# A change to a kernel

A Trainium2 kernel in raw Bass. Each change is traced through the code before it is run; then its result is given, and at the end why.

## The inputs

From the reference program:

~~~python
D_MODEL = 1024
BATCH = 1
SEQ = 512
DEPTH = 2
DEC_BATCH = 8
DEC_SEQ = 1
PAST_LEN = 4096
PAGE_SIZE = 128
N_MEM = 256
E_SSM = D_MODEL // 2
SSM_GROUP = 16
N_SSM_GROUPS = E_SSM // SSM_GROUP
SSM_STATE = 64
DT_MIN = 1e-3
DT_MAX = 1e-1
E_CONV = D_MODEL // 2
CONV_WIDTH = 31
E_XATT = D_MODEL // 2
N_XHEADS = 4
XHEAD_DIM = E_XATT // N_XHEADS
EPS = 1e-6
IN_SIZES = (E_SSM, E_SSM, 2 * E_CONV, E_CONV, E_XATT, E_XATT, D_MODEL, D_MODEL, D_MODEL)
IN_TOTAL = int(sum(IN_SIZES))
IN_SPLITS = [int(v) for v in np.cumsum(IN_SIZES)[:-1]]
kernel_name = "s5_conformer_memxattn_gated_hybrid_step"
~~~

The reference program's inputs, by name, type and shape:

~~~text
x_prompt: float32 [1, 512, 1024]
x_sample: float32 [8, 1, 1024]
mem_prompt: float32 [1, 256, 1024]
state_ssm_re: float32 [2, 8, 32, 64]
state_ssm_im: float32 [2, 8, 32, 64]
state_conv: float32 [2, 8, 30, 512]
cache_mem_k: float32 [2, 8, 256, 4, 128]
cache_mem_v: float32 [2, 8, 256, 4, 128]
norm_g: float32 [2, 1024]
w_in: float32 [2, 1024, 6656]
ssm_a_re: float32 [2, 32, 64]
ssm_a_im: float32 [2, 32, 64]
ssm_log_dt: float32 [2, 32]
ssm_b_re: float32 [2, 32, 64, 16]
ssm_b_im: float32 [2, 32, 64, 16]
ssm_c_re: float32 [2, 32, 16, 64]
ssm_c_im: float32 [2, 32, 16, 64]
ssm_d: float32 [2, 512]
w_glu: float32 [2, 512, 512]
b_glu: float32 [2, 512]
w_br_ssm: float32 [2, 512, 1024]
conv_w: float32 [2, 31, 512]
conv_b: float32 [2, 512]
conv_ln_g: float32 [2, 512]
conv_ln_b: float32 [2, 512]
w_br_conv: float32 [2, 512, 1024]
mem_norm_g: float32 [2, 1024]
w_k: float32 [2, 1024, 512]
w_v: float32 [2, 1024, 512]
w_br_xatt: float32 [2, 512, 1024]
w_out: float32 [2, 1024, 1024]
final_norm_g: float32 [1024]
~~~

## The kernel

This version passes the check below. Parts that the changes do not touch are left out, as marked.

~~~python
from contextlib import ExitStack
import concourse.bass as bass
from concourse import mybir
F32 = mybir.dt.float32
F32R = mybir.dt.float32r
ALU = mybir.AluOpType
ACT = mybir.ActivationFunctionType
AX = mybir.AxisListType
P = 128
D = 1024
SEQ = 512
LAYERS = 2
NB = 8
MEM = 256
KT = D // P
E = 512
ET = E // P
HEADS = 4
G, H, S = 32, 16, 64
Q = G // 2
QH = Q // 2
T = 8
C = SEQ // T
TAPS = 31
HC = 4 * C + 4
EPS = 1e-6
SCALE = P ** -0.5
# ... lines 28 to 34 stand in the diff
PI_BELOW = 3.1415925
ROUND = 12582912.0
class Steps:
    def __init__(self, eng, sem):
        self.eng, self.sem, self.n = eng, sem, 0
    def run(self, ins, behind=0):
        self.n += 1
        ins.then_inc(self.sem, 1)
        if behind < self.n:
            self.eng.wait_ge(self.sem, self.n - behind)
# ... lines 45 to 47 left out
def build(nc, x_prompt, x_sample, mem_prompt, state_ssm_re, state_ssm_im, state_conv, cache_mem_k,
          cache_mem_v, norm_g, w_in, ssm_a_re, ssm_a_im, ssm_log_dt, ssm_b_re, ssm_b_im, ssm_c_re,
          ssm_c_im, ssm_d, w_glu, b_glu, w_br_ssm, conv_w, conv_b, conv_ln_g, conv_ln_b, w_br_conv,
          mem_norm_g, w_k, w_v, w_br_xatt, w_out, final_norm_g, y_prompt, y_sample, ssm_re_p, ssm_im_p,
          conv_p, mem_k_p, mem_v_p, ssm_re_s, ssm_im_s, conv_s):
    ctx = ExitStack()
    def sb(name, shape, dt=F32):
        return ctx.enter_context(nc.sbuf_tensor(name, shape, dt))
    def sem(name):
        return ctx.enter_context(nc.semaphore(name))
    with ctx:
        xT = sb("xT", [P, KT, 2, HC])
        h_hi = sb("h_hi", [P, KT, 2, HC], F32R)
        h_lo = sb("h_lo", [P, KT, 2, HC], F32R)
        w_hi = sb("w_hi", [P, 2, KT * P], F32R)
        w_lo = sb("w_lo", [P, 2, KT * P], F32R)
        w_st = sb("w_st", [P, 2, KT * P])
        wd_at = nc.sbuf_base
        w_dir = sb("w_dir", [P, 2, 12 * P])
        q = sb("q", [P, ET, 2, HC])
        sg = sb("sg", [P, 2, 2, HC])
# ... lines 69 to 71 left out
        vec = sb("vec", [P, 88])
# ... lines 73 to 79 left out
        s0 = sb("s0", [P, 2, NB, Q])
# ... lines 81 to 90 left out
        r_at = nc.sbuf_base
        rlen = 13312
        rreg = sb("rreg", [P, rlen])
        assert v_at == z_at + 4 * 12 * 2 * HC
        def at(base, off, limit, name, shape, dt=F32):
            n = 1
            for d in shape[1:]:
                n *= d
            assert off + n <= limit, (name, off + n, limit)
            return nc.alloc_sbuf_tensor_at(name, shape, dt, offset=base + 4 * off)
        def zr(name, off, shape):
            return at(z_at, off, 12 * 2 * HC, name, shape)
        def ur(name, off, shape):
            return at(u_at, off, ET * 2 * HC, name, shape)
        def rr(name, off, shape):
            return at(r_at, off, rlen, name, shape)
        z = zr("z", 0, [P, 3, ET, 2, HC])
        m_hi = at(z_at, 0, 10**6, "m_hi", [P, KT, 2, HC], F32R)
        m_lo = at(z_at, KT * 2 * HC, 10**6, "m_lo", [P, KT, 2, HC], F32R)
# ... lines 110 to 121 left out
        cT = zr("cT", 1536, [P, 2, Q, H])
# ... lines 123 to 125 left out
        xsrow = rr("xsrow", 6144, [NB, D])
        memn0 = rr("memn0", 7168, [P, KT, MEM])
        memn = rr("memn", 4224, [P, KT, MEM])
        memg = rr("memg", 6272, [P, KT, MEM])
        kb = rr("kb", 0, [P, 4, 2, E])
        ktok = rr("ktok", 4096, [P, 2, E])
        ps = rr("ps", 4096, [32, MEM])
        pm = zr("pm", 5216, [P, 2, NB, 32])
        qrow = zr("qrow", 4608, [NB, E])
        qs = zr("qs", 5120, [P, HEADS, NB])
        qk = zr("qk", 5152, [P, 2, E])
        sK = zr("sK", 6176, [P, 2, NB * HEADS])
        vtok = rr("vtok", 5120, [P, 2, E])
        kT = rr("kT", 6144, [P, HEADS, MEM])
        pr = rr("pr", 7168, [P, 2, HEADS, MEM])
        oxs = rr("oxs", 7168, [32, E])
        pT = rr("pT", 9216, [P, HEADS, 2, SEQ])
        sq = rr("sq", 0, [P, KT, 2, HC])
        ht = rr("ht", 9216, [P, 2, 2, HC])
        rs = rr("rs", 10256, [P, 2, HC])
        U = rr("U", 0, [P, Q, 2, UC])
        wl = rr("wl", 2560, [P, QH, 2, 2 * S])
        V = rr("V", 4608, [P, 2, QH, T + 1, H])
        Mt = rr("Mt", 6912, [P, G // 2, T * H])
# ... lines 150 to 168 stand in the diff
        acc_ps = [ctx.enter_context(nc.psum_tensor(f"acc{i}", [P, 2, 512], F32)) for i in range(2)]
        mp = ctx.enter_context(nc.psum_tensor("mp", [P, 4, 512], F32))
        u_dram = nc.dram_tensor("u_scratch", (E, 2, HC), F32).ap()
        y_dram = nc.dram_tensor("y_scratch", (E, 2, HC), F32).ap()
        k_dram = nc.dram_tensor("k_scratch", (G, H, T * H), F32).ap()
        m_dram = nc.dram_tensor("m_scratch", (P, KT * MEM), F32).ap()
        w_loaded = [sem(f"w_loaded{i}") for i in range(2)]
        w_staged_free = sem("w_staged_free")
# ... lines 177 to 179 left out
        dve_steps = sem("dve_steps")
        act_steps = sem("act_steps")
        loop_steps = sem("loop_steps")
        sm = {n: sem(n) for n in """
            x_in mem_in consts x_tr x_ev mem_sq mem_var mem_rt mem_nrm mem_tr mem_ev mem_out fin_used
            fin_var fin_rt fin_y fin_tr fin_ev fin_out0 fin_out1 fin_out2 fin_out3 fin_out_s""".split()}
        entered = {e: sem(f"entered_{e}") for e in ("sp", "pe")}
        per = """
            dt_in=16 dt_wide=1 p_in=176 c_in=128 b_in=64 s_in=32 mg_in=16 sq_done=8 sq_used=1 var_done=1
            rstd_done=1 ht_done=8 hhi_done=8 h_done=1 par_tr=1 par_ev=1 c_tr=1 c_ev=1 s0_tr=1 s0_ev=1 memg_done=1
            kv_used=6 kv_ev=2 kT_tr=1 kT_ev=1 kv_out=32 q_ev=4 dt_exp=1 sin_arg=1 par_act=1 sc_done=4
            nb_done=4 exp_done=4 p_norm=4 pT_tr=4 pT_ev=4 pv_done=1 pv_ev=1 kb_in0=64 kb_in1=64 kb_in2=64 kb_in3=64
            qs_done=1 qrow_tr=1 qrow_ev=1 bc_done=8 kq_done=8 scs_done=1 nbs_done=1 exps_done=1 ps_norm=1 psT_tr=1 pm_ev=1 pvs_done=8
            oxs_ev=1 oxT_tr=1 ox_done=1 u_ev=4 u_out=16 U_clear=1 U_in=192 val_ev=8 v_done=4 v_last_done=4
            wt_done=2 w_tr=2 wl_ev=2 s_done=2 s_free=2 V_done=2 k_done=2 k_free=2 k_ev=2 k_out=32 m_clear=1
# ... lines 195 to 202 stand in the diff
        def wait(eng, l, name, value):
# ... lines 204 to 214 stand in the diff
        assert n == UNITS
        for d in (use, unit):
            d["vb"] -= 4
        def acc(i):
            return cv[:, i, 0, :, 0:HC]
# ... lines 220 to 225 left out
        def _(sp):
            xp = x_prompt[0].rearrange("(c i s) d -> s c i d", s=2, i=4)
            for s in range(2):
# ... lines 229 to 237 stand in the diff
                wo = w_out[l].rearrange("(k p) c -> p k c", p=P)
                def section(name, pairs, cols, first=0, src=win):
                    sp.sem_inc(entered["sp"], 1)
                    with sp.Fori(first, first + pairs) as it:
                        for k, col in enumerate(cols):
                            ring_load(src[:, :, bass.ds(col(it), P)], k, l * UNITS + unit[name] + it * 2 + k)
                def straight(c0):
                    return [lambda it, k=k: (it * 2 + k) * P + c0 for k in range(2)]
# ... lines 246 to 254 left out
                for r0, n, src in rows:
                    sp.dma_start(prow[r0:r0 + n, :], src).then_inc(sm["p_in"], 16)
                sp.dma_start(cwrow[:, :], conv_w[l].rearrange("k (i c) -> (k i) c", c=P)).then_inc(sm["p_in"], 16)
                sp.dma_start(drow[:, :], ssm_d[l].rearrange("(q x) -> q x", x=2 * H)).then_inc(sm["p_in"], 16)
                def kv_load(i):
                    src = (w_k, w_v)[i // 4][l].rearrange("(k p) c -> p k c", p=P)
                    if i >= 2:
                        if i - 2 == 3:
                            wait(sp, l, "acc_ready0", 1)
                        else:
                            wait(sp, l, "kv_used", i - 1 - (i > 5))
                    sp.dma_start(w_dir[:, i % 2, 0:2 * E].rearrange("p (k c) -> p k c", c=E),
                                 src[:, 2 * (i % 4):2 * (i % 4) + 2, :]).then_inc(d_loaded[i % 2], 16)
# ... lines 268 to 279 left out
                for ri, src in enumerate((state_ssm_re, state_ssm_im)):
                    sp.dma_start(srow[:, ri, :], src[l].rearrange("b (q e) p -> (b q) (e p)", e=2)).then_inc(sm["s_in"], 16)
# ... lines 282 to 296 left out
                wait(sp, l, "acc_ready1", 1)
# ... lines 298 to 314 left out
                sp.sem_inc(entered["sp"], 1)
# ... lines 316 to 336 left out
                section("za", 2, straight(E))
                toeplitz(1)
                section("zb", 1, straight(4 * E))
                sp.dma_start(conv_s[l, :, 0:TAPS - 2, :], state_conv[l, :, 1:TAPS - 1, :]).then_inc(sm["vo_out"], 16)
# ... lines 341 to 350 left out
                sp.dma_start(u[:, :, :, :].rearrange("p i a c -> p i (a c)"), y_dram.rearrange("(i p) a c -> p i (a c)", p=P)).then_inc(sm["y_in"], 16)
                section("zb", 1, straight(4 * E), first=1)
                wait(sp, l, "acc_done", 4)
# ... lines 354 to 393 stand in the diff
                wait(sp, l, "vo_out", 48)
                sp.sem_inc(entered["sp"], 1)
            yp = y_prompt[0].rearrange("(c i s) d -> s i c d", s=2, i=4)
# ... lines 397 to 406 left out
        def _(pool):
# ... lines 408 to 412 left out
            pool.sem_inc(w_staged_free, 2)
            with pool.Fori(0, LAYERS) as l:
                def low(slot, n):
                    pool.wait_ge(w_hi_done, n + 1)
                    pool.tensor_tensor(w_lo[:, slot, :], w_st[:, slot, :], w_hi[:, slot, :].bitcast(F32),
                                       ALU.subtract).then_inc(w_staged_free, 1)
                def pairs(name, first, count):
                    with pool.Fori(first, first + count) as it:
                        for k in range(2):
                            low(k, l * UNITS + unit[name] + it * 2 + k)
                def glu_v(i):
                    wait(pool, l, "val_ev", 2 * i + 2)
                    for a in range(2):
                        blk = vx[:, bass.ds(i, 1), 8 + 4 * a:12 + 4 * a, 4:4 + C].rearrange("p i b c -> p (i b) c")
                        pool.tensor_tensor(blk, blk, sg[:, i % 2, a, 0:4 * C].rearrange("p (b c) -> p b c", c=C), ALU.mult)
                    s = v_s[:, i, :].rearrange("p (a c) -> p a c", a=2)
                    pool.tensor_tensor(s, s, sg[:, i % 2, :, 4 * C:HC], ALU.mult).then_inc(sm["v_done"], 1)
                    wait(pool, l, "v_done", i + 1)
                    pool.sem_inc(sm["sg_free"], 1)
                pairs("v", 0, 2)
                glu_v(0)
                pairs("q", 0, 1)
                glu_v(1)
                pairs("q", 1, 1)
                pairs("u", 0, 2)
                pairs("vb", 2, 2)
                glu_v(2)
                pairs("zx", 0, 1)
                glu_v(3)
# ... lines 442 to 448 stand in the diff
            def transpose(out, in_, n):
                return pe.transpose(out, in_, ident[0:n, 0:n])
            pe.wait_ge(sm["consts"], 3)
# ... lines 452 to 472 left out
            with pe.Fori(0, LAYERS) as l:
                def split_product(pair, use_n, slot, n, hi, lo, tiles_done=None):
                    pe.wait_ge(w_staged_free, n + 3)
                    wait(pe, l, f"acc_free{pair}", use_n + 1)
                    for k in range(KT):
                        if tiles_done and k >= KT - 2:
                            wait(pe, l, tiles_done, k + 1)
                        for p, (w, x) in enumerate(((w_hi, hi), (w_lo, hi), (w_hi, lo))):
                            for a in range(2):
                                last = pe.matmul(acc_ps[pair][:, a, 0:HC], w[:, slot, k * P:(k + 1) * P], x[:, k, a, :],
                                                 start=(k == 0 and p == 0), stop=(k == KT - 1 and p == 2))
                    last.then_inc(acc_ready[pair], 1)
                def in_section(name, first, pairs):
                    pe.sem_inc(entered["pe"], 1)
# ... lines 487 to 501 left out
                for i in range(8):
                    wait(pe, l, f"d_loaded{i % 2}", 16 * (i // 2 + 1))
                    if i % 4 == 0:
                        wait(pe, l, f"acc_free{i // 4}", 1)
# ... lines 506 to 510 left out
                    if i % 4 == 3:
                        last.then_inc(acc_ready[i // 4], 1)
# ... lines 513 to 518 left out
                last.then_inc(sm["s0_tr"], 1)
# ... lines 520 to 523 left out
                last.then_inc(sm["c_tr"], 1)
# ... lines 525 to 527 left out
                wait(pe, l, "c_ev", 1)
# ... lines 529 to 532 left out
                last.then_inc(sm["kT_tr"], 1)
                in_section("v", 1, 1)
                in_section("q", 0, 2)
                def scores(i):
                    if i < 2:
                        wait(pe, l, "q_ev", 4)
                        wait(pe, l, "kT_ev", 1)
                        wait(pe, l, "s0_ev", 1)
                        if i:
                            wait(pe, l, "qrow_ev", 1)
                            pe.sem_inc(entered["pe"], 1)
# ... lines 544 to 585 left out
                pe.sem_inc(entered["pe"], 1)
# ... lines 587 to 596 left out
                pe.sem_inc(entered["pe"], 1)
# ... lines 598 to 608 left out
                pe.sem_inc(entered["pe"], 1)
# ... lines 610 to 627 left out
                def lag_matrices(f):
                    wait(pe, l, "V_done", f + 1)
                    wait(pe, l, *(("ox_done", 1), ("s_free", 2))[f])
                    pe.sem_inc(entered["pe"], 1)
# ... lines 632 to 678 left out
                in_section("zb", 0, 1)
                wait(pe, l, "acc_done", ET)
                wait(pe, l, "vs_ev", 1)
                for i in range(ET):
                    for a in range(2):
                        last = pe.matmul(mp[:, a, 0:HC], ones[:, :], acc(i)[:, a, :], start=(i == 0), stop=(i == ET - 1))
                last.then_inc(sm["mean_done"], 1)
                in_section("zb", 1, 1)
# ... lines 687 to 692 left out
                for g in range(2):
                    wait(pe, l, f"d_loaded{g}", 80)
                    for j in range(2):
                        wait(pe, l, f"acc_free{j}", use["glu"] // 2 + g + 1)
                        for k in range(ET):
                            for a in range(2):
                                last = pe.matmul(acc_ps[j][:, a, 0:HC], w_dir[:, g, k * 2 * P + j * P:k * 2 * P + (j + 1) * P],
# ... lines 700 to 720 stand in the diff
                    for k in range(2):
                        split_product(k, it + use["out"] // 2, k, l * UNITS + unit["out"] + it * 2 + k, m_hi, m_lo, "m_done")
            for k in range(KT):
# ... lines 724 to 742 left out
        def _(act):
# ... lines 744 to 767 left out
            with act.Fori(0, LAYERS) as l:
                def high(slot, loads):
                    act.wait_ge(w_loaded[slot], loads * 16)
                    act.copy(w_hi[:, slot, :], w_st[:, slot, :]).then_inc(w_hi_done, 1)
                def section(name, first, pairs, evac, bump=None):
                    with act.Fori(first, first + pairs) as it:
                        for k in range(2):
                            wait(act, l, f"acc_ready{k}", it + use[name] // 2 + 1)
                            high(k, l * (UNITS // 2) + unit[name] // 2 + it + 2)
                            evac(it, k)
                high(0, l * (UNITS // 2) + 1)
                high(1, l * (UNITS // 2) + 1)
                wait(act, l, "var_done", 1)
                act.activation(rs[:, :, :], rs[:, :, :], ACT.Sqrt).then_inc(sm["rstd_done"], 1)
                for k in range(KT):
                    wait(act, l, "ht_done", k + 1)
                    act.copy(h_hi[:, k, :, :], ht[:, k % 2, :, :]).then_inc(sm["hhi_done"], 1)
                wait(act, l, "par_ev", 1)
                act.activation(tiny[:, 0, :], vec[:, 64:80], ACT.Exp).then_inc(sm["dt_exp"], 1)
# ... lines 787 to 789 left out
                wait(act, l, "acc_ready0", 1)
                act.copy(ktok[:, :, :], acc_ps[0][:, :, :]).then_inc(sm["kv_ev"], 1)
                wait(act, l, "kv_ev", 1)
                act.sem_inc(acc_free[0], 1)
                wait(act, l, "acc_ready1", 1)
# ... lines 795 to 802 stand in the diff
                    act.copy(tile(q, it * 2 + k), acc_ps[k][:, :, 0:HC]).then_inc(acc_free[k], 1)
                def to_v(i):
                    name = "v" if i < 2 else "vb"
                    base = l * (UNITS // 2) + unit[name] // 2 + i + 2
                    wait(act, l, "acc_ready0", use[name] // 2 + i + 1)
                    high(0, base)
                    wait(act, l, "sg_free", i + 1)
                    act.activation(sg[:, i % 2, :, :], acc_ps[0][:, :, 0:HC], ACT.Sigmoid).then_inc(sm["val_ev"], 1)
                    wait(act, l, "val_ev", 2 * i + 1)
                    act.sem_inc(acc_free[0], 1)
                    wait(act, l, "acc_ready1", use[name] // 2 + i + 1)
                    high(1, base)
                    for a in range(2):
                        act.copy(vx[:, i, 8 + 4 * a:12 + 4 * a, 4:4 + C], acc_ps[1][:, a, 0:4 * C].rearrange("p (b c) -> p b c", c=C))
                    act.copy(v_s[:, i, :].rearrange("p (a c) -> p a c", a=2), acc_ps[1][:, :, 4 * C:HC]).then_inc(sm["val_ev"], 1)
# ... lines 818 to 823 stand in the diff
                act.sem_inc(sm["q_ev"], 4)
                def exps(i):
                    wait(act, l, "nb_done", i + 1)
                    if i >= 2:
                        wait(act, l, "pT_tr", i - 1)
                    for hd in range(HEADS):
                        last = act.activation(pr[:, i % 2, hd, :], mp[:, 2 * (i % 2) + hd // 2, (hd % 2) * MEM:(hd % 2 + 1) * MEM],
                                              ACT.Exp, bias=stat[:, 16 + 4 * i + hd:17 + 4 * i + hd], scale=SCALE,
                                              accum_out=stat[:, 32 + 4 * i + hd:33 + 4 * i + hd])
                    last.then_inc(sm["exp_done"], 1)
                def keep_probabilities(i):
                    wait(act, l, "pT_tr", i + 1)
                    act.copy(pT[:, :, :, i * P:(i + 1) * P],
# ... lines 837 to 839 left out
                act.copy(qrow[:, :], mp[0:NB, 2, :]).then_inc(sm["qrow_ev"], 1)
                exps(0)
                exps(1)
                wait(act, l, "s0_ev", 1)
                wait(act, l, "par_ev", 1)
                def to_u(it, k):
                    act.copy(tile(u, it * 2 + k), acc_ps[k][:, :, 0:HC]).then_inc(acc_free[k], 1)
# ... lines 847 to 852 left out
                wait(act, l, "acc_free1", use["u"] // 2 + 3)
# ... lines 854 to 857 left out
                act.copy(g3(q), mp[:, :, :].rearrange("p h (a c) -> p h a c", a=2)).then_inc(sm["pv_ev"], 1)
# ... lines 859 to 863 left out
                def to_z(x):
                    def evac(it, k):
                        act.activation(tile(z[:, x, :, :, :], it * 2 + k), acc_ps[k][:, :, 0:HC], ACT.Silu).then_inc(acc_free[k], 1)
# ... lines 867 to 869 left out
                act.copy(oxs[:, :], mp[0:32, 2, :]).then_inc(sm["oxs_ev"], 1)
                def turned_inputs(f):
                    wait(act, l, "w_tr", f + 1)
                    for ri in range(2):
                        last = act.copy(wl[:, :, :, ri * S:(ri + 1) * S].rearrange("p q e s -> p (q e) s"),
# ... lines 875 to 884 left out
                section("zx", 1, 1, to_z(2))
# ... lines 886 to 888 left out
                section("za", 0, 2, to_z(0))
                gelu_outputs(1)
                section("zb", 0, 1, to_z(1))
                for i in range(ET):
                    wait(act, l, "cent_done", i + 1)
                    act.activation(lsq(i), acc(i), ACT.Square).then_inc(sm["lsq_done"], 1)
                section("zb", 1, 1, to_z(1))
                wait(act, l, "lvar_done", 1)
                act.activation(lst[:, :, :], lst[:, :, :], ACT.Sqrt).then_inc(sm["lrstd_done"], 1)
# ... lines 898 to 920 stand in the diff
                with act.Fori(0, 3) as it:
                    for k in range(2):
                        wait(act, l, f"acc_ready{k}", it + use["out"] // 2 + 1)
                        high(k, l * (UNITS // 2) + unit["out"] // 2 + it + 2)
# ... lines 925 to 929 left out
            for i in range(4):
# ... lines 931 to 933 left out
                act.copy(yrow[:, i % 2, :], mp[:, 2 * (i % 2):2 * (i % 2) + 2, :].rearrange("p b c -> p (b c)")).then_inc(sm["fin_ev"], 1)
            act.wait_ge(sm["fin_tr"], 5)
            act.copy(ysr[:, :], mp[0:NB, 0:2, :].rearrange("p b c -> p (b c)")).then_inc(sm["fin_ev"], 1)
        @block.vector
        def _(dve):
            steps = Steps(dve, dve_steps)
            run = steps.run
            def tt(out, a, b, op, behind=0):
                run(dve.tensor_tensor(out, a, b, op), behind)
# ... lines 943 to 946 left out
            def cmul(dr, di, xr, xi, yr, yi, a, b):
                tt(a, xr, yr, ALU.mult)
                tt(b, xi, yi, ALU.mult)
                tt(b, a, b, ALU.subtract)
                tt(a, xr, yi, ALU.mult)
                tt(di, xi, yr, ALU.mult)
                tt(di, a, di, ALU.add)
                run(dve.tensor_copy(dr, b))
            dve.wait_ge(sm["mem_sq"], 1)
            ts(stat[:, 6:8], stat[:, 0:2], 1.0 / D, EPS, ALU.mult, ALU.add)
# ... lines 957 to 961 left out
            dve.wait_ge(sm["consts"], 3)
            tt(eye2[:, :], ident[0:2 * H, 0:H], ident[0:2 * H, H:2 * H], ALU.add)
            steps.clear()
# ... lines 965 to 970 stand in the diff
                dve.tensor_copy(prow[64:80, :].rearrange("q (e p) -> q e p", e=2),
                                dtrow[64:80, :].unsqueeze(2).to_broadcast([16, 2, S])).then_inc(sm["dt_wide"], 1)
                wait(dve, l, "par_tr", 1)
                run(dve.tensor_copy(vec[:, :], mp[:, 2, 0:88]))
                run(dve.tensor_copy(cw[:, :], mp[:, 2, P:P + TAPS * ET]))
# ... lines 976 to 978 left out
                for k in range(KT):
                    run(dve.tensor_scalar(memg[:, k, :], memn[:, k, :], vec[:, 56 + k:57 + k], None, ALU.mult))
                dve.sem_inc(sm["memg_done"], 1)
                wait(dve, l, "sq_used", 1)
                ts(rs[:, :, :], mp[:, 0:2, 0:HC], 1.0 / D, EPS, ALU.mult, ALU.add)
                dve.reciprocal(rs[:, :, :], rs[:, :, :]).then_inc(sm["var_done"], 1)
                wait(dve, l, "rstd_done", 1)
                def h_low(k):
                    wait(dve, l, "hhi_done", k + 1)
                    run(dve.tensor_tensor(h_lo[:, k, :, :], ht[:, k % 2, :, :], h_hi[:, k, :, :].bitcast(F32), ALU.subtract))
                for k in range(KT):
                    if k >= 2:
                        h_low(k - 2)
                    stt(ht[:, k % 2, :, :], xT[:, k, :, :], vec[:, 48 + k:49 + k], rs[:, :, :], ALU.mult, ALU.mult)
                    dve.sem_inc(sm["ht_done"], 1)
# ... lines 994 to 1005 stand in the diff
                tt(tiny[:, 2, :], aim, tiny[:, 0, :], ALU.mult)
                ts(tiny[:, 4, :], tiny[:, 2, :], 1.0 / TWO_PI, ROUND, ALU.mult, ALU.add)
                run(dve.tensor_scalar(tiny[:, 4, :], tiny[:, 4, :], ROUND, None, ALU.subtract))
                stt(tiny[:, 5, :], tiny[:, 4, :], -PI2_HI, tiny[:, 2, :], ALU.mult, ALU.add)
                stt(tiny[:, 5, :], tiny[:, 4, :], -PI2_MID, tiny[:, 5, :], ALU.mult, ALU.add)
                stt(tiny[:, 5, :], tiny[:, 4, :], -PI2_LO, tiny[:, 5, :], ALU.mult, ALU.add)
# ... lines 1012 to 1014 left out
                run(dve.tensor_scalar(tiny[:, 6, :], tiny[:, 6, :], TWO_PI / 4, None, ALU.add))
# ... lines 1016 to 1023 left out
                tt(tiny[:, 5, :], tiny[:, 5, :], tiny[:, 6, :], ALU.add)
                run(dve.reciprocal(tiny[:, 5, :], tiny[:, 5, :]))
                run(dve.tensor_scalar(tiny[:, 6, :], pw[:, 0, :, 1], 1.0, None, ALU.subtract))
                tt(tiny[:, 7, :], tiny[:, 6, :], are, ALU.mult)
                tt(tiny[:, 8, :], pw[:, 1, :, 1], aim, ALU.mult)
                tt(tiny[:, 7, :], tiny[:, 7, :], tiny[:, 8, :], ALU.add)
                tt(tiny[:, 9, :], tiny[:, 7, :], tiny[:, 5, :], ALU.mult)
                tt(tiny[:, 7, :], pw[:, 1, :, 1], are, ALU.mult)
# ... lines 1032 to 1037 stand in the diff
                    cmul(pw[:, 0, :, lo + 1:2 * lo + 1], pw[:, 1, :, lo + 1:2 * lo + 1], pw[:, 0, :, 1:lo + 1], pw[:, 1, :, 1:lo + 1],
                         pw[:, 0, :, lo:lo + 1].to_broadcast([P, Q, lo]), pw[:, 1, :, lo:lo + 1].to_broadcast([P, Q, lo]), a, b)
                run(dve.tensor_copy(lv[:, 0, :, :], pw[:, :, :, T]))
                for k in range(5):
# ... lines 1042 to 1057 left out
                def convolution(i, part):
# ... lines 1059 to 1064 left out
                    for k in (range(TAPS // 2) if part == 0 else range(TAPS // 2, TAPS)):
                        src = vx[:, i, 8 - k % 8:16 - k % 8, 4 - k // 8:4 - k // 8 + C]
# ... lines 1067 to 1100 left out
                def input_matrices(f):
# ... lines 1102 to 1113 left out
                    tt(o[0], o[0], ta, ALU.subtract, behind=1)
                    tt(o[1], o[1], tb, ALU.add)
                    dve.sem_inc(sm["wt_done"], 1)
                def output_matrices(f):
# ... lines 1118 to 1121 left out
                    c = [cT[:, i, qs, :].unsqueeze(2).to_broadcast([P, QH, T + 1, H]) for i in range(2)]
# ... lines 1123 to 1126 left out
                    tt(V[:, 1], p[0], c[1], ALU.mult, behind=1)
                    tt(tb, p[1], c[0], ALU.mult, behind=2)
                    tt(V[:, 0], V[:, 0], ta, ALU.subtract, behind=1)
# ... lines 1130 to 1135 stand in the diff
                    tt(qk[:, :, :], kb[:, b % 4, :, :], mp[:, b % 4, :].unsqueeze(1).to_broadcast([P, 2, E]), ALU.mult)
                    run(dve.tensor_reduce(sK[:, :, b * HEADS:(b + 1) * HEADS], qk[:, :, :].rearrange("p m (h d) -> p m h d", h=HEADS),
                                          op=ALU.add, axis=AX.X))
# ... lines 1139 to 1179 left out
                def scan(f):
                    qs = slice(f * QH, (f + 1) * QH)
                    def level(k, first, n):
                        d = 1 << k
                        dst = X[:, :, :, NB + 1 + first:XC:2 * d]
                        src = X[:, :, :, NB + 1 + first - d:XC - d:2 * d]
# ... lines 1186 to 1209 left out
                def keep_lags(f):
# ... lines 1211 to 1218 left out
                    tt(kt[:, :, 0:H], kt[:, :, 0:H], ta, ALU.add)
# ... lines 1220 to 1233 left out
                run(dve.tensor_copy(so[0:Q, 0:2, :].rearrange("p a c -> p (a c)"), mp[0:Q, 0, 0:2 * P]))
                run(dve.tensor_copy(so[:, 2:4, :].rearrange("p a c -> p (a c)"), mp[:, 0, 2 * P:4 * P]))
                dve.sem_inc(sm["sfin_ev"], 1)
                wait(dve, l, "st_tr", 1)
                for r in range(2):
                    run(dve.tensor_copy(cs[:, :, 4 * r:4 * r + 4, 0:TAPS - 1],
                                        mp[:, 1 + r, 0:480].rearrange("p (i b k) -> p i b k", i=ET, b=4)))
                for i in range(ET):
# ... lines 1242 to 1249 stand in the diff
                    run(dve.tensor_reduce(v_s[:, i, :], cst[:, :, :], op=ALU.add, axis=AX.X))
                    run(dve.tensor_scalar(cv[:, i, 0, :, 4 * C:HC], v_s[:, i, :].rearrange("p (a c) -> p a c", a=2),
                                          vec[:, 20 + i:21 + i], None, ALU.add))
                    dve.sem_inc(sm["acc_done"], 1)
                wait(dve, l, "mean_done", 1)
                for i in range(ET):
                    stt(acc(i), mp[:, 0:2, 0:HC], -1.0 / E, acc(i), ALU.mult, ALU.add)
                    dve.sem_inc(sm["cent_done"], 1)
                for i in range(ET):
                    if i == 0:
# ... lines 1260 to 1266 stand in the diff
                ts(lst[:, :, :], mp[:, 2:4, 0:HC], 1.0 / E, EPS, ALU.mult, ALU.add)
                dve.reciprocal(lst[:, :, :], lst[:, :, :]).then_inc(sm["lvar_done"], 1)
                wait(dve, l, "lrstd_done", 1)
                for i in range(ET):
                    stt(acc(i), acc(i), vec[:, 24 + i:25 + i], lst[:, :, :], ALU.mult, ALU.mult)
# ... lines 1272 to 1304 stand in the diff
                    for k in range(2):
                        wait(dve, l, f"acc_ready{k}", it + use["out"] // 2 + 1)
                        xj = xT[:, bass.ds(it * 2 + k, 1), :, :].rearrange("p j a c -> p (j a) c")
                        inner.run(dve.tensor_tensor(xj, acc_ps[k][:, :, 0:HC], xj, ALU.add))
                        dve.sem_inc(acc_free[k], 1)
                        dve.sem_inc(sm["x_sum"], 1)
                    inner.clear()
            dve.wait_ge(sm["fin_used"], 1)
            ts(rs[:, :, :], mp[:, 0:2, 0:HC], 1.0 / D, EPS, ALU.mult, ALU.add)
            dve.reciprocal(rs[:, :, :], rs[:, :, :]).then_inc(sm["fin_var"], 1)
            dve.wait_ge(sm["fin_rt"], 1)
            for k in range(KT):
                stt(xT[:, k, :, :], xT[:, k, :, :], vec[:, 80 + k:81 + k], rs[:, :, :], ALU.mult, ALU.mult)
# ... lines 1318 to 1320 left out
INS = ("x_prompt", "x_sample", "mem_prompt", "state_ssm_re", "state_ssm_im", "state_conv", "cache_mem_k",
       "cache_mem_v", "norm_g", "w_in", "ssm_a_re", "ssm_a_im", "ssm_log_dt", "ssm_b_re", "ssm_b_im", "ssm_c_re",
       "ssm_c_im", "ssm_d", "w_glu", "b_glu", "w_br_ssm", "conv_w", "conv_b", "conv_ln_g", "conv_ln_b",
       "w_br_conv", "mem_norm_g", "w_k", "w_v", "w_br_xatt", "w_out", "final_norm_g")
OUTS = ((1, SEQ, D), (NB, 1, D), (LAYERS, 1, G, S), (LAYERS, 1, G, S), (LAYERS, 1, TAPS - 1, E),
        (LAYERS, 1, MEM, HEADS, P), (LAYERS, 1, MEM, HEADS, P), (LAYERS, NB, G, S), (LAYERS, NB, G, S),
        (LAYERS, NB, TAPS - 1, E))
# ... lines 1328 to 1342 left out
~~~

## The check

Each version is built for the chip and then run in the instruction-level simulator with its race detector on. The run must end, and the outputs must be finite and agree with the reference within bounds. A version can fail by a data race, a semaphore race, a deadlock, NaN or inf, wrong values, a read of memory that it has not written, or a refusal by the build. The simulator fills memory that was never written with NaN and refuses most reads of bytes that still belong to an earlier tile.

## Change 1, to the kernel above

~~~diff
--- before.py
+++ after.py
@@ -28,7 +28,7 @@
 XC = NB + 1 + C
 UC = NB + C + NB
 YC = NB + C
-UNITS = 60
+UNITS = 72
 TWO_PI = 6.283185307179586
 PI2_HI, PI2_MID = 6.28125, 0.0019350051879882812
 PI2_LO = TWO_PI - PI2_HI - PI2_MID
@@ -150,19 +150,19 @@
         X = rr("X", 8960, [P, 2, QH, XC + NB])
         t1 = rr("t1", 10256, [P, QH * (T + 1) * H])
         t2 = rr("t2", 11408, [P, QH * (T + 1) * H])
-        br = rr("br", 0, [P, 3, ET, 2, HC])
+        br_hi = at(r_at, 0, rlen, "br_hi", [P, 3, ET, 2, HC], F32R)
+        br_lo = at(r_at, 3 * ET * 2 * HC, rlen, "br_lo", [P, 3, ET, 2, HC], F32R)
         cv = at(v_at, 0, 10**6, "cv", [P, ET, 2, 2, 2 * (C + 4) * 2])
         cs = rr("cs", 8320, [P, ET, NB, TAPS])
         cst = rr("cst", 9312, [P, NB, TAPS])
         crw = rr("crw", 9560, [120, 2, E])
-        lst = rr("lst", 11624, [P, 2, HC])
-        mj = rr("mj", 12144, [P, 2, HC])
+        lst = rr("lst", 12480, [P, 2, HC])
+        mj = ur("mj", 0, [P, 2, 2, HC])
+        tj = ur("tj", 2 * 2 * HC, [P, 2, HC])
         kt = at(wd_at, 0, 24 * P, "kt", [2 * H, QH, T * H])
         cacc = at(wd_at, 16 * P, 24 * P, "cacc", [P, 2, T, C])
-        so = rr("so", 12664, [P, 4, P])
-        nst = rr("nst", 11624, [32, E])
-        nss = rr("nss", 12144, [NB, E])
-        tj = rr("tj", 11624, [P, 2, HC])
+        so = at(wd_at, 8 * P, 12 * P, "so", [P, 4, P])
+        nrow = at(wd_at, 20 * P, 24 * P, "nrow", [64, E])
         yrow = rr("yrow", 4224, [P, 2, D])
         ysr = rr("ysr", 6272, [NB, D])
         xsc = rr("xsc", 7296, [P, KT, NB])
@@ -195,8 +195,8 @@
             m_in=256 x_done=2 y_done=2 y_ev=8 y_out=160 y_in=16 sn_done=1 sfin_tr=1 sfin_ev=1 sfin_out=64
             st_in=32 st_tr=1 st_ev=1 vs_tr=2 vs_ev=1 vo_out=48 acc_done=4 mean_done=1
             cent_done=4 lsq_done=4 lsq_used=1 lvar_done=1 lrstd_done=1 ln_done=4 ln_silu=4 br_b_done=4
-            br_x_done=1 glu_sg=4 br_a_done=4 gate_sg=24 sg_free=32 m_done=8 x_sum=8 z_ev=1 acc_ready0=45
-            acc_ready1=45 acc_free0=45 acc_free1=45 d_loaded0=272 d_loaded1=272""".split()
+            br_x_done=1 glu_sg=4 br_a_done=4 gate_sg=24 sg_free=32 m_done=8 x_sum=8 z_ev=1 b_ready=24 b_free=24 acc_ready0=33
+            acc_ready1=33 acc_free0=33 acc_free1=33 d_loaded0=80 d_loaded1=80""".split()
         per = {n: int(k) for n, k in (x.split("=") for x in per)}
         sm.update({n: sem(n) for n in per})
         acc_ready, acc_free, d_loaded = ([sm[f"{n}{i}"] for i in range(2)] for n in ("acc_ready", "acc_free", "d_loaded"))
@@ -204,11 +204,11 @@
             eng.wait_ge(sm[name], l * per[name] + value)
         use, n = {}, 0
         for name, k in (("kv", 2), ("v", 4), ("q", 4), ("u", 4), ("vb", 4), ("zx", 4), ("za", 4), ("zb", 4),
-                        ("glu", 4), ("gates", 48), ("out", 8)):
+                        ("glu", 4), ("gates", 24), ("out", 8)):
             use[name] = n
             n += k
         unit, n = {}, 0
-        for name, k in (("v", 4), ("q", 4), ("u", 4), ("vb", 4), ("zx", 4), ("za", 4), ("zb", 4), ("gates", 24),
+        for name, k in (("v", 4), ("q", 4), ("u", 4), ("vb", 4), ("zx", 4), ("za", 4), ("zb", 4), ("gates", 36),
                         ("out", 8)):
             unit[name] = n
             n += k
@@ -229,9 +229,9 @@
                 sp.dma_start(xrow[s * C:(s + 1) * C, :, :], xp[s]).then_inc(sm["x_in"], 16)
             sp.dma_start(xsrow[:, :], x_sample[:, 0, :]).then_inc(sm["x_in"], 16)
             sp.dma_start(mrow[:, :, :], mem_prompt[0].rearrange("(m p) d -> p m d", p=P)).then_inc(sm["mem_in"], 16)
-            def ring_load(src, slot, n):
+            def ring_load(src, slot, n, width=P):
                 sp.wait_ge(w_staged_free, n + 1)
-                sp.dma_start(w_st[:, slot, :].rearrange("p (k c) -> p k c", c=P), src).then_inc(w_loaded[slot], 16)
+                sp.dma_start(w_st[:, slot, :].rearrange("p (k c) -> p k c", c=width), src).then_inc(w_loaded[slot], 16)
             with sp.Fori(0, LAYERS) as l:
                 sp.dma_start(dtrow[64:80, :], ssm_log_dt[l].rearrange("(q e) -> q e", e=2)).then_inc(sm["dt_in"], 16)
                 win = w_in[l].rearrange("(k p) c -> p k c", p=P)
@@ -354,40 +354,23 @@
                 for g in range(2):
                     sp.dma_start(w_dir[:, g, 0:2 * E].rearrange("p (k c) -> p k c", c=2 * P),
                                  w_glu[l].rearrange("(k p) c -> p k c", p=P)[:, :, g * 2 * P:(g + 1) * 2 * P]).then_inc(d_loaded[g], 16)
-                branch_w = (w_br_ssm, w_br_conv, w_br_xatt)
-                def branch_load(it, jj):
-                    wait(sp, l, "acc_ready1", it * 6 + use["gates"] // 2 - 1 + jj)
-                    sp.sem_inc(entered["sp"], 1)
-                    for x in range(3):
-                        sp.dma_start(w_dir[:, jj, x * 4 * P:(x + 1) * 4 * P].rearrange("p (k c) -> p k c", c=P),
-                                     branch_w[x][l].rearrange("(k p) c -> p k c", p=P)[:, :, bass.ds((it * 2 + jj) * P, P)]).then_inc(d_loaded[jj], 16)
-                def gate_load(it, m):
-                    it, m = it + m // 6, m % 6
-                    ring_load(win[:, :, bass.ds(7 * E + (m % 3) * D + (it * 2 + m // 3) * P, P)], m % 2,
-                              l * UNITS + unit["gates"] + it * 6 + m)
-                gate_load(0, 0)
-                gate_load(0, 1)
                 wait(sp, l, "sfin_ev", 1)
                 sp.dma_start(ssm_re_p[l, 0].rearrange("(q e) p -> q (e p)", e=2), so[0:Q, 0, :]).then_inc(sm["sfin_out"], 16)
                 sp.dma_start(ssm_im_p[l, 0].rearrange("(q e) p -> q (e p)", e=2), so[0:Q, 1, :]).then_inc(sm["sfin_out"], 16)
                 sp.dma_start(ssm_re_s[l].rearrange("b (q e) p -> (b q) (e p)", e=2), so[:, 2, :]).then_inc(sm["sfin_out"], 16)
                 sp.dma_start(ssm_im_s[l].rearrange("b (q e) p -> (b q) (e p)", e=2), so[:, 3, :]).then_inc(sm["sfin_out"], 16)
                 wait(sp, l, "vs_ev", 1)
-                sp.dma_start(conv_p[l, 0], nst[2:32, :]).then_inc(sm["vo_out"], 16)
-                sp.dma_start(conv_s[l, :, TAPS - 2, :], nss[:, :]).then_inc(sm["vo_out"], 16)
-                with sp.Fori(0, 3) as it:
-                    branch_load(it, 0)
-                    gate_load(it, 2)
-                    gate_load(it, 3)
-                    branch_load(it, 1)
-                    for m in range(4, 8):
-                        gate_load(it, m)
-                branch_load(3, 0)
-                gate_load(3, 2)
-                gate_load(3, 3)
-                branch_load(3, 1)
-                gate_load(3, 4)
-                gate_load(3, 5)
+                sp.dma_start(conv_p[l, 0], nrow[2:32, :]).then_inc(sm["vo_out"], 16)
+                sp.dma_start(conv_s[l, :, TAPS - 2, :], nrow[32:32 + NB, :]).then_inc(sm["vo_out"], 16)
+                branch_w = (w_br_ssm, w_br_conv, w_br_xatt)
+                with sp.Fori(0, 2) as it:
+                    for m in range(18):
+                        x, j = m // 3 % 3, it * 4 + m // 9 * 2
+                        n = l * UNITS + unit["gates"] + it * 18 + m
+                        if m % 3 < 2:
+                            ring_load(win[:, :, bass.ds((j + m % 3) * P + 7 * E + x * D, P)], m % 2, n)
+                        else:
+                            ring_load(branch_w[x][l].rearrange("(k p) c -> p k c", p=P)[:, :, bass.ds(j * P, 2 * P)], m % 2, n, 2 * P)
                 section("out", 4, straight(0), src=wo)
                 wait(sp, l, "kv_out", 32)
                 wait(sp, l, "sfin_out", 64)
@@ -442,7 +425,7 @@
                 pairs("zx", 1, 1)
                 pairs("za", 0, 2)
                 pairs("zb", 0, 2)
-                pairs("gates", 0, 12)
+                pairs("gates", 0, 18)
                 pairs("out", 0, 4)
         @block.tensor
         def _(pe):
@@ -700,21 +683,23 @@
                                                  u[:, k, a, :], start=(k == 0), stop=(k == ET - 1))
                         last.then_inc(acc_ready[j], 1)
                 pe.sem_inc(entered["pe"], 1)
-                with pe.Fori(0, 4) as it:
-                    for jj in range(2):
-                        for x in range(3):
-                            m = jj * 3 + x
-                            un = it * 6 + use["gates"] // 2 + m
-                            split_product(0, un, m % 2, l * UNITS + unit["gates"] + it * 6 + m, h_hi, h_lo)
-                            if x == 0:
-                                wait(pe, l, f"d_loaded{jj}", it * 48 + 80 + 48)
-                            wait(pe, l, ("br_a_done", "br_b_done", "br_x_done")[x], (4, 4, 1)[x])
-                            wait(pe, l, "acc_free1", un + 1)
+                with pe.Fori(0, 2) as it:
+                    for m in range(18):
+                        x, n = m // 3 % 3, l * UNITS + unit["gates"] + it * 18 + m
+                        if m % 3 < 2:
+                            split_product(m % 3, it * 6 + use["gates"] // 2 + m // 3, m % 2, n, h_hi, h_lo)
+                            continue
+                        wait(pe, l, ("br_a_done", "br_b_done", "br_x_done")[x], (4, 4, 1)[x])
+                        pe.wait_ge(w_staged_free, n + 3)
+                        for jj in range(2):
+                            wait(pe, l, "b_free", it * 12 + m // 3 * 2 + jj + 1)
                             for k in range(ET):
-                                for a in range(2):
-                                    last = pe.matmul(acc_ps[1][:, a, 0:HC], w_dir[:, jj, (x * 4 + k) * P:(x * 4 + k + 1) * P],
-                                                     br[:, x, k, a, :], start=(k == 0), stop=(k == ET - 1))
-                            last.then_inc(acc_ready[1], 1)
+                                c0 = (k * 2 + jj) * P
+                                for p, (w, b) in enumerate(((w_hi, br_hi), (w_lo, br_hi), (w_hi, br_lo))):
+                                    for a in range(2):
+                                        last = pe.matmul(mp[:, 2 * jj + a, 0:HC], w[:, m % 2, c0:c0 + P], b[:, x, k, a, :],
+                                                         start=(k == 0 and p == 0), stop=(k == ET - 1 and p == 2))
+                            last.then_inc(sm["b_ready"], 1)
                 wait(pe, l, "m_done", 6)
                 pe.sem_inc(entered["pe"], 1)
                 with pe.Fori(0, 4) as it:
@@ -795,8 +780,6 @@
                 act.copy(vtok[:, :, :], acc_ps[1][:, :, :]).then_inc(sm["kv_ev"], 1)
                 wait(act, l, "kv_ev", 2)
                 act.sem_inc(acc_free[1], 1)
-                wait(act, l, "kT_tr", 1)
-                act.copy(kT[:, :, :].rearrange("p h m -> p (h m)"), mp[:, 2:4, :].rearrange("p b c -> p (b c)")).then_inc(sm["kT_ev"], 1)
                 def tile(ap, i):
                     return ap[:, bass.ds(i, 1), :, :].rearrange("p i a c -> p (i a) c")
                 def to_q(it, k):
@@ -818,6 +801,8 @@
                     wait(act, l, "val_ev", 2 * i + 2)
                     act.sem_inc(acc_free[1], 1)
                 to_v(0)
+                wait(act, l, "kT_tr", 1)
+                act.copy(kT[:, :, :].rearrange("p h m -> p (h m)"), mp[:, 2:4, :].rearrange("p b c -> p (b c)")).then_inc(sm["kT_ev"], 1)
                 to_v(1)
                 section("q", 0, 2, to_q)
                 wait(act, l, "acc_free1", use["u"] // 2 + 1)
@@ -898,23 +883,29 @@
                 wait(act, l, "acc_free1", use["glu"] // 2 + 1)
                 act.sem_inc(sm["z_ev"], 1)
                 for i in range(ET):
+                    wait(act, l, "ln_done", i + 1)
+                    act.activation(acc(i), acc(i), ACT.Silu, bias=vec[:, 28 + i:29 + i]).then_inc(sm["ln_silu"], 1)
+                for i in range(ET):
                     wait(act, l, f"acc_ready{i % 2}", use["glu"] // 2 + i // 2 + 1)
                     wait(act, l, "sg_free", 4 + i + 1)
                     act.activation(sg[:, i % 2, :, :], acc_ps[i % 2][:, :, 0:HC], ACT.Sigmoid,
                                    bias=vec[:, 16 + i:17 + i]).then_inc(sm["glu_sg"], 1)
                     wait(act, l, "glu_sg", i + 1)
                     act.sem_inc(acc_free[i % 2], 1)
-                for i in range(ET):
-                    wait(act, l, "ln_done", i + 1)
-                    act.activation(acc(i), acc(i), ACT.Silu, bias=vec[:, 28 + i:29 + i]).then_inc(sm["ln_silu"], 1)
-                with act.Fori(0, 4) as it:
-                    for m in range(6):
-                        wait(act, l, "acc_ready0", it * 6 + use["gates"] // 2 + m + 1)
-                        high(m % 2, l * (UNITS // 2) + unit["gates"] // 2 + it * 3 + m // 2 + 2)
-                        wait(act, l, "sg_free", it * 6 + 8 + m + 1)
-                        act.activation(sg[:, m % 2, :, :], acc_ps[0][:, :, 0:HC], ACT.Sigmoid).then_inc(sm["gate_sg"], 1)
-                        wait(act, l, "gate_sg", it * 6 + m + 1)
-                        act.sem_inc(acc_free[0], 1)
+                with act.Fori(0, 2) as it:
+                    for m in range(18):
+                        ahead = l * (UNITS // 2) + unit["gates"] // 2 + it * 9 + m // 2 + 2
+                        if m % 3 == 2:
+                            wait(act, l, "b_ready", it * 12 + m // 3 * 2 + 2)
+                            high(m % 2, ahead)
+                            continue
+                        wait(act, l, f"acc_ready{m % 3}", it * 6 + use["gates"] // 2 + m // 3 + 1)
+                        high(m % 2, ahead)
+                        g = m // 3 * 2 + m % 3
+                        wait(act, l, "sg_free", it * 12 + 8 + g + 1)
+                        act.activation(sg[:, m % 3, :, :], acc_ps[m % 3][:, :, 0:HC], ACT.Sigmoid).then_inc(sm["gate_sg"], 1)
+                        wait(act, l, "gate_sg", it * 12 + g + 1)
+                        act.sem_inc(acc_free[m % 3], 1)
                 def square(j):
                     wait(act, l, "x_sum", j + 1)
                     act.activation(tile(sq, j), tile(xT, j), ACT.Square).then_inc(sm["sq_done"], 1)
@@ -965,6 +956,7 @@
             for i in range(2):
                 dve.sem_inc(acc_free[i], 1)
             dve.sem_inc(sm["sg_free"], 2)
+            dve.sem_inc(sm["b_free"], 2)
             with dve.Fori(0, LAYERS) as l:
                 dve.sem_inc(layers_begun, 1)
                 wait(dve, l, "dt_in", 16)
@@ -994,12 +986,6 @@
                 h_low(KT - 2)
                 h_low(KT - 1)
                 dve.sem_inc(sm["h_done"], 1)
-                wait(dve, l, "s0_tr", 1)
-                dve.tensor_copy(s0[:, :, :, :].rearrange("p a b q -> p (a b q)"), mp[:, 0, 0:2 * P]).then_inc(sm["s0_ev"], 1)
-                wait(dve, l, "c_tr", 1)
-                dve.tensor_copy(cT[:, :, :, :].rearrange("p a q h -> p (a q h)"), mp[:, 3, :]).then_inc(sm["c_ev"], 1)
-                wait(dve, l, "s0_ev", 1)
-                wait(dve, l, "c_ev", 1)
                 are, aim = vec[:, 0:16], vec[:, 32:48]
                 wait(dve, l, "dt_exp", 1)
                 tt(tiny[:, 1, :], are, tiny[:, 0, :], ALU.mult)
@@ -1032,6 +1018,12 @@
                 tt(tiny[:, 8, :], tiny[:, 6, :], aim, ALU.mult)
                 tt(tiny[:, 7, :], tiny[:, 7, :], tiny[:, 8, :], ALU.subtract)
                 tt(tiny[:, 10, :], tiny[:, 7, :], tiny[:, 5, :], ALU.mult)
+                wait(dve, l, "s0_tr", 1)
+                dve.tensor_copy(s0[:, :, :, :].rearrange("p a b q -> p (a b q)"), mp[:, 0, 0:2 * P]).then_inc(sm["s0_ev"], 1)
+                wait(dve, l, "c_tr", 1)
+                dve.tensor_copy(cT[:, :, :, :].rearrange("p a q h -> p (a q h)"), mp[:, 3, :]).then_inc(sm["c_ev"], 1)
+                wait(dve, l, "s0_ev", 1)
+                wait(dve, l, "c_ev", 1)
                 for lo in (1, 2, 4):
                     a = tiny[:, 0:lo, :].rearrange("p k q -> p q k")
                     b = tiny[:, 4:4 + lo, :].rearrange("p k q -> p q k")
@@ -1130,6 +1122,9 @@
                     stt(V[:, 1].rearrange("p q s h -> p (q s h)"), V[:, 1].rearrange("p q s h -> p (q s h)"), -1.0, t2[:, :],
                         ALU.mult, ALU.subtract)
                     dve.sem_inc(sm["V_done"], 1)
+                def split(value, x, i):
+                    run(dve.tensor_copy(br_hi[:, x, i, :, :], value))
+                    run(dve.tensor_tensor(br_lo[:, x, i, :, :], value, br_hi[:, x, i, :, :].bitcast(F32), ALU.subtract))
                 for b in range(NB):
                     wait(dve, l, f"kb_in{b % 4}", 16 * (b // 4 + 1))
                     wait(dve, l, "bc_done", b + 1)
@@ -1242,8 +1237,8 @@
                     run(dve.tensor_copy(cs[:, i, :, TAPS - 1], v_s[:, i, :]))
                 dve.sem_inc(sm["st_ev"], 1)
                 wait(dve, l, "vs_tr", 2)
-                run(dve.tensor_copy(nst[:, :], mp[0:32, 3, :]))
-                run(dve.tensor_copy(nss[:, :], mp[0:NB, 0, :]))
+                run(dve.tensor_copy(nrow[0:32, :], mp[0:32, 3, :]))
+                run(dve.tensor_copy(nrow[32:32 + NB, :], mp[0:NB, 0, :]))
                 dve.sem_inc(sm["vs_ev"], 1)
                 for i in range(ET):
                     tt(cst[:, :, :], cs[:, i, :, :], taps[:, i, :].unsqueeze(1).to_broadcast([P, NB, TAPS]), ALU.mult)
@@ -1260,7 +1255,8 @@
                         wait(dve, l, "acc_free1", use["za"] // 2 + 1)
                         wait(dve, l, "y_ev", 8)
                         wait(dve, l, "y_out", 160)
-                    tt(br[:, 2, i, :, :], q[:, i, :, :], z[:, 2, i, :, :], ALU.mult)
+                    tt(q[:, i, :, :], q[:, i, :, :], z[:, 2, i, :, :], ALU.mult)
+                    split(q[:, i, :, :], 2, i)
                 dve.sem_inc(sm["br_x_done"], 1)
                 wait(dve, l, "lsq_used", 1)
                 wait(dve, l, "vo_out", 48)
@@ -1272,33 +1268,36 @@
                     dve.sem_inc(sm["ln_done"], 1)
                 wait(dve, l, "z_ev", 1)
                 for i in range(ET):
+                    wait(dve, l, "ln_silu", i + 1)
+                    tt(acc(i), acc(i), z[:, 1, i, :, :], ALU.mult)
+                    split(acc(i), 1, i)
+                    dve.sem_inc(sm["br_b_done"], 1)
+                for i in range(ET):
                     wait(dve, l, "glu_sg", i + 1)
-                    tt(br[:, 0, i, :, :], u[:, i, :, :], sg[:, i % 2, :, :], ALU.mult)
+                    tt(u[:, i, :, :], u[:, i, :, :], sg[:, i % 2, :, :], ALU.mult)
                     dve.sem_inc(sm["sg_free"], 1)
-                    tt(br[:, 0, i, :, :], br[:, 0, i, :, :], z[:, 0, i, :, :], ALU.mult)
+                    tt(u[:, i, :, :], u[:, i, :, :], z[:, 0, i, :, :], ALU.mult)
+                    split(u[:, i, :, :], 0, i)
                     dve.sem_inc(sm["br_a_done"], 1)
-                for i in range(ET):
-                    wait(dve, l, "ln_silu", i + 1)
-                    tt(br[:, 1, i, :, :], acc(i), z[:, 1, i, :, :], ALU.mult)
-                    dve.sem_inc(sm["br_b_done"], 1)
                 steps.clear()
-                with dve.Fori(0, 4) as it:
+                with dve.Fori(0, 2) as it:
                     inner = Steps(dve, loop_steps)
-                    for jj in range(2):
-                        for x in range(3):
-                            m = jj * 3 + x
-                            wait(dve, l, "acc_ready1", it * 6 + use["gates"] // 2 + m + 1)
-                            wait(dve, l, "gate_sg", it * 6 + m + 1)
-                            inner.run(dve.tensor_tensor((mj if x == 0 else tj)[:, :, :], acc_ps[1][:, :, 0:HC], sg[:, m % 2, :, :], ALU.mult))
-                            dve.sem_inc(acc_free[1], 1)
-                            dve.sem_inc(sm["sg_free"], 1)
-                            if x:
-                                inner.run(dve.tensor_tensor(mj[:, :, :], mj[:, :, :], tj[:, :, :], ALU.add))
-                        j = it * 2 + jj
-                        hi, lo = (t[:, bass.ds(j, 1), :, :].rearrange("p j a c -> p (j a) c") for t in (m_hi, m_lo))
-                        inner.run(dve.tensor_copy(hi, mj[:, :, :]))
-                        inner.run(dve.tensor_tensor(lo, mj[:, :, :], hi.bitcast(F32), ALU.subtract))
-                        dve.sem_inc(sm["m_done"], 1)
+                    for g in range(12):
+                        x, jj, n = g // 2 % 3, g % 2, it * 12 + g + 1
+                        mine = mj[:, jj, :, :]
+                        wait(dve, l, "b_ready", n)
+                        wait(dve, l, "gate_sg", n)
+                        inner.run(dve.tensor_tensor(mine if x == 0 else tj[:, :, :], mp[:, 2 * jj:2 * jj + 2, 0:HC], sg[:, jj, :, :], ALU.mult))
+                        dve.sem_inc(sm["b_free"], 1)
+                        dve.sem_inc(sm["sg_free"], 1)
+                        if x:
+                            inner.run(dve.tensor_tensor(mine, mine, tj[:, :, :], ALU.add))
+                        if x == 2:
+                            j = it * 4 + g // 6 * 2 + jj
+                            hi, lo = (t[:, bass.ds(j, 1), :, :].rearrange("p j a c -> p (j a) c") for t in (m_hi, m_lo))
+                            inner.run(dve.tensor_copy(hi, mine))
+                            inner.run(dve.tensor_tensor(lo, mine, hi.bitcast(F32), ALU.subtract))
+                            dve.sem_inc(sm["m_done"], 1)
                     inner.clear()
                 with dve.Fori(0, 4) as it:
                     inner = Steps(dve, loop_steps)
~~~

### Trace

1. Hunks in order.
- `UNITS` 60 to 72.
- `br` becomes F32R `br_hi`/`br_lo` in rreg; `lst` moves to 12480; `mj`, `tj` go into u's region; `so` and the new `nrow` go into `w_dir`.
- `per`: new `b_ready=24`, `b_free=24`; acc counts 33; `d_loaded` 80.
- `use` gates 24, `unit` gates 36.
- `ring_load` gains `width`.
- SP: `branch_load`/`gate_load` and their waits are removed; stores read `nrow`; 2×18 ring loads.
- Pool: 18 gate pairs.
- PE: gate products into `acc_ps`, branch products into `mp` banks `2*jj+a`.
- ACT: kT copy after `to_v(0)`; Silu before the GLU sigmoids; new gate loop.
- DVE: `b_free` primed with 2; s0/cT copies later; `split`; `nrow` copies; in-place q, acc, u products; new merge loop.

2. Counts. Units: 7×4+36+8 = 72, so the assert holds. Uses: 2+28+4+24+8 = 66, minus the 4 folded for vb = 62, which is 31 per accumulator, not 33. The passing code gave 2+28+4+48+8 = 90, or 45 each. So the running `n` is not reduced by `d["vb"] -= 4`, which only shifts vb's index, and 66/2 = 33 is the matching figure. `use["gates"]//2` = 17, `use["out"]//2` = 29, plus 4 out trips = 33. `d_loaded`: 4 kv loads and 1 GLU load per slot, 5×16 = 80. Semaphores grow by two.

3. Space. `3*ET*2*HC` = 6240, so `br_lo` ends at 12480 and `lst` at 13000 ≤ 13312. `mj` 0..1040 and `tj` 1040..1560 fit in 2080. `so` is 1024..1536 against limit 1536; `nrow` is 2560..3072 against limit 3072. All asserts hold.

4. Do `so` and `nrow` meet the GLU weights? `w_dir` slot 0 is 0..1536 and slot 1 is 1536..3072. The GLU loads write `0:2*E` of each slot: 0..1024 and 1536..2560. Both new tensors sit in the gaps, as do the next layer's kv loads. `kt` covers 0..1024 and is clear of `so`. `cacc` covers 2048..3072 and overlaps `nrow`. `cacc`'s users are among the left-out lines; the printed `convolution` is DVE code defined before the `nrow` copies, and `run` waits for completion. The next layer is held off by `wait(dve, l, "vo_out", 48)`.

5. `nrow[32:32 + NB]` is written from `mp[0:NB, 0, :]`. The output starts at partition 32, a quadrant start, with one PSUM input and 8 partitions. The SP reads `nrow[2:32]` and `nrow[32:40]` after `vs_ev`, both written under that name.

6. Does `br` overwrite live rreg data? The new range 6240..12480 takes in Mt, X, t1, t2, cs (8320..9312), cst (9312..9560) and crw. `br_lo[:,2]` is 10400..12480, over X, t1 and t2, written after `y_ev` 8 and `y_out` 160. X's other reader is PE's output matmuls, closed by `y_ev` 8. cs, cst and crw lie under `br_lo[:,1]` (8320..10400), written after `ln_silu`, long after `st_tr` and the DVE reduces. `br_lo[:,0]` (6240..8320) covers Mt, written after `glu_sg`, which follows the y path. `nst`, `nss` and `so` have left rreg, so their stores no longer read there. Next-layer `sq` (0..4160) is written after `x_sum`, which follows the out products, and those follow the branch matmuls on PE.

7. Can `mj` overwrite u while it is read? PE's GLU matmuls read every `u[:, k]` for both g. DVE writes `u[:, 0]` in place after only `glu_sg` ≥ 1. That increment follows `acc_ready0` for g=0, j=0. The matmuls for (g=0, j=1) and for g=1 still read `u[:, k, a, :]` for k = 0..3. PE's waits there are `d_loaded{g}` and `acc_free{j}` at `use["glu"]//2+g+1`.
- (0,1) waits for `acc_free1` ≥ 16, met by the zb evacuation, and runs straight after (0,0).
- (1,0) waits for `acc_free0` ≥ 17, which ACT gives right after `wait(act, l, "glu_sg", 1)`. The same event releases DVE's `tt(u[:, 0], u[:, 0], sg[:, 0], mult)`.
No semaphore orders DVE's write of `u[:, 0]` against PE's read of `u[:, 0]` in (0,1), (1,0) or (1,1). DVE's earlier waits (`z_ev`, `ln_silu` 4) precede ACT's GLU sigmoids and say nothing about those matmuls. The passing code wrote to `br` and left u read-only. The Trainium skill's page "Trainium Architecture — The Big Picture" states that engines are ordered only by semaphores. This is an unordered write against reads on every schedule, and the values would be wrong too if DVE wins.

8. Is that point reached? The reordered ACT and DVE waits need checking.
- The kT copy now follows `to_v(0)`. PE issues the first v pair, waits `c_ev`, transposes kT, then does v pair 1. `to_v(0)` needs only the first pair, assuming the left-out lines 525 to 527 hold it. `high(0, base)` needs loads and pool's `low`; pool runs `pairs("v",0,2)` before `glu_v(0)`, and units 2 and 3 are copied inside `to_v(0)`. No cycle shows.
- `c_ev` now comes after the tiny chain, which needs `par_act` from ACT in lines 787 to 789, ahead of the kv copies. No PE step past `c_ev` is needed.
- kT goes to `mp[:, 2:4]` after `c_ev`; scores wait `kT_ev` and `s0_ev`.
- The Silu loop needs `ln_done`, which needs `vo_out` 48. SP waits `acc_done` 4, `sfin_ev` and `vs_ev`, all earlier on DVE.
- `q` in place: its other readers finish before `y_ev`, as far as printed.

9. Gate loop, briefly. Slots are `m % 2` with `unit["gates"]` = 28, so parity holds. `acc_ready{m%3}` runs 18..29. `b_free` is 2 primed plus 24 per layer, and the wait `it*12 + m//3*2 + jj + 1` passes for the first two groups. ACT's `high` for m=2 waits `b_ready` 2, which needs `b_free` 1 and 2, both primed. `sg_free` for g=0 needs 9: 2 primed, 4 from pool, and 3 from the GLU loop. `mj` writes follow `steps.clear()` and `b_ready`, after all u reads. `m_hi` tiles overlay z, whose reads end before the loop. The `mp` banks 2–3 read for `lst` precedes `br_a_done`.

10. Operands. DVE writes F32R with `tensor_copy` and `tensor_tensor`, as `m_hi` and `m_lo` are written. Each matmul output of 260 columns sits in one bank with `start` on its first matmul. The 2P-wide load fills 4×256 = 1024 of the slot.

11. Weighing. The build asserts close and no deadlock appears in the printed lines. The certain fault is step 7: the DVE write of `u[:, 0]` after `glu_sg` 1 is unordered against the remaining GLU matmuls reading u, in layer 0. The forecast is that the race detector reports a data race there, before any wrong value reaches an output.

Verdict before the run: it fails with a data race (chance of passing: 4 in 100).

### Result

The version failed with a data race.

~~~text
RaceCondition: Single-core race (core 0)
WRITE(u_53) without proper synchronization with prior op READ(u_53) which is PE instruction #1810, but this WRITE is only synchronized with PE instructions through #1793.
Prior Instruction I-3421 :  PE Matmult wait:S[acc_free1]>=R[PE_tmp_3409] out=[dt.float32@acc1_set:[[1024, 128], [1, 260]]] in=[dt.float32@u_53_set:[[2080, 128], [1, 260]], dt.float32@w_dir_set+1664:[[3072, 128], [1, 128]]] start_tensor_calc=True stop_tensor_calc=False tile_size=(128, 128) tile_position=(0, 0) 
Current Instruction I-6841 : DVE TensorTensor wait:S[glu_sg]>=R[DVE_tmp_5871] out=[dt.float32@u_53_set:[[2080, 128], [1, 520]]] in=[dt.float32@u_53_set:[[2080, 128], [1, 520]], dt.float32@sg_set:[[1040, 128], [1, 520]]] op=AluOpType.mult  update:S[dve_steps]++1
~~~

## Trying a fix

Step 7 found this: PE #1810 is a GLU matmul into `acc1` reading `u`; DVE's in-place product waits only `glu_sg`, covering PE through #1793. The repair makes DVE wait for the final GLU product, `acc_ready1` at `use["glu"] // 2 + 2`, before its first write to `u`.

~~~diff
--- before.py
+++ after.py
@@ -1273,4 +1273,5 @@
                     split(acc(i), 1, i)
                     dve.sem_inc(sm["br_b_done"], 1)
+                wait(dve, l, "acc_ready1", use["glu"] // 2 + 2)
                 for i in range(ET):
                     wait(dve, l, "glu_sg", i + 1)
~~~

The last GLU matmul raises `acc_ready1` to 17 in layer 0, after every PE read of `u`; `mj` and `tj` are covered too. No cycle arises: ACT's first two sigmoids need `sg_free` 5 and 6, which the two primed counts and Pool's four supply, and they release both accumulators. No count or space changes. The remaining risk is a second fault in the merge loop or the second layer, which the race hid. Chance of passing: 84 in 100.

The patched version passed the check.

The run confirms that DVE's `u` products now follow the last GLU matmul and that the race hid no second fault the check can see; the patched version was not run on a chip. The wait cures the fault and keeps every line of the change. It gives up DVE's overlap of the first product with the later GLU matmuls, since an in-place write of `u[:, 0]` has to follow the reads of `u[:, 0]` in (1,1), and `acc_ready1` counts that product only as a whole.

## Why change 1 failed

The deciding rule comes from the Trainium skill, page "Trainium Architecture — The Big Picture": engines run in parallel and are ordered only by semaphores. The earlier passing kernel had the same GLU matmuls and the same `glu_sg` wait; it was safe because two reads of u need no order. By that skill rule a chip would be exposed too: the later matmuls could read gated u and give wrong gates (not run).

The trace in hindsight. Step 7 decided it: of the three unordered readers that it listed, the message names (1,1). Step 6 is false in three placements. X spans 8960..10256, so it lies under `br_lo[:,1]`, not `br_lo[:,2]`. crw spans 9560..10584, so it reaches into `br_lo[:,2]`. Mt spans 6912..8960, so it reaches into `br_lo[:,1]`. The step is also incomplete: t1 spans 10256..11408 and begins under `br_lo[:,1]`, t2 ends at 12560 under the new `lst`, and V (4608..6912), which reaches into `br_lo[:,0]`, is not listed. Step 4 is false where it puts the next layer's kv loads in the gaps: they write 0..1024 and 1536..2560, as the GLU loads do, and so stay clear of `so` and `nrow`. The patched version keeps this layout and passes, so these slips did not change the verdict. Steps 4 (`cacc` against `nrow`), 6 (readers of X, Mt, crw) and 8 (kT order, `par_act`, readers of q) rested on left-out lines. The patched version keeps all those lines, which settles them for the simulator only. The trace named no second fault, and the run showed none.

To carry over. When a change makes an instruction write a tile that it only read before, list every other read of the old contents, by its own engine, another engine or a DMA, and check that waits or explicit drains, direct or through a chain, put the write after all of them, not only after the group that produced its own input.
